# A change to a kernel

A Trainium2 kernel in Tile. Each change is traced through the code before it is run; then its result is given, and at the end why.

## The inputs

From the reference program:

~~~python
D_MODEL = 1024
BATCH = 1
SEQ = 1024
DEPTH = 2
CHUNK = 64
PAST_CHUNKS = 8
BAND = (PAST_CHUNKS + 1) * CHUNK
PAD = PAST_CHUNKS * CHUNK
N_LAYERS_A = DEPTH // 2
N_LAYERS_B = DEPTH - N_LAYERS_A
HEAD_DIM = 64
A_HEADS = D_MODEL // HEAD_DIM
A_WIDTH = A_HEADS * HEAD_DIM
MAX_REL = 128
B_HEADS = D_MODEL // (2 * HEAD_DIM)
B_WIDTH = B_HEADS * 2 * HEAD_DIM
ROT_DIM = HEAD_DIM // 4
ROPE_THETA = 500000.0
Q_BLOCK = 128
RMS_EPS = 1e-6
NEG_INF = -1e30
kernel_name = "yoco_chunked_relpos_diff_attention_trunk"
_drawn_inputs = setup_inputs
def setup_inputs(seed: int = 0) -> dict:
    key = jax.random.key(seed)
    ks = jax.random.split(key, 20)
    f32 = jnp.float32
    nrm = lambda k, shp, s: jax.random.normal(k, shp, f32) * s
    x = jax.random.normal(ks[0], (BATCH, SEQ, D_MODEL), f32)
    offset = jax.random.randint(ks[1], (BATCH, 1), 0, 64, dtype=jnp.int32) * CHUNK
    positions = (offset + jnp.arange(SEQ, dtype=jnp.int32)[None, :]).astype(jnp.int32)
    return {
        "x": x,
        "positions": positions,
        "a_norm_pre": 1.0 + nrm(ks[2], (N_LAYERS_A, D_MODEL), 0.01),
        "a_w_in": nrm(ks[3], (N_LAYERS_A, D_MODEL, 4 * A_WIDTH), D_MODEL ** -0.5),
        "a_rel_bias": nrm(ks[4], (N_LAYERS_A, A_HEADS, 2 * MAX_REL + 1), 0.5),
        "a_w_out": nrm(ks[5], (N_LAYERS_A, A_WIDTH, D_MODEL), A_WIDTH ** -0.5),
        "a_norm_post": 1.0 + nrm(ks[6], (N_LAYERS_A, D_MODEL), 0.01),
        "kv_norm": 1.0 + nrm(ks[7], (D_MODEL,), 0.01),
        "kv_w": nrm(ks[8], (D_MODEL, 2 * B_WIDTH), D_MODEL ** -0.5),
        "b_norm_pre": 1.0 + nrm(ks[9], (N_LAYERS_B, D_MODEL), 0.01),
        "b_w_in": nrm(ks[10], (N_LAYERS_B, D_MODEL, 2 * B_WIDTH), D_MODEL ** -0.5),
        "b_lambda_q1": nrm(ks[11], (N_LAYERS_B, HEAD_DIM), 0.1),
        "b_lambda_k1": nrm(ks[12], (N_LAYERS_B, HEAD_DIM), 0.1),
        "b_lambda_q2": nrm(ks[13], (N_LAYERS_B, HEAD_DIM), 0.1),
        "b_lambda_k2": nrm(ks[14], (N_LAYERS_B, HEAD_DIM), 0.1),
        "b_subln": 1.0 + nrm(ks[15], (N_LAYERS_B, 2 * HEAD_DIM), 0.01),
        "b_w_out": nrm(ks[16], (N_LAYERS_B, B_WIDTH, D_MODEL), B_WIDTH ** -0.5),
        "b_norm_post": 1.0 + nrm(ks[17], (N_LAYERS_B, D_MODEL), 0.01),
    }
def setup_inputs(seed=0):
    import zlib
    import numpy as np
    out = dict(_drawn_inputs(seed))
    spreads = {}
    factors = {'a_norm_pre': 3.009,
     'a_norm_post': 5.557,
     'kv_norm': 7.52,
     'b_norm_pre': 7.511,
     'b_subln': 8.0,
     'b_norm_post': 8.0}
    for name, (base, spread) in spreads.items():
        noise = np.random.default_rng([zlib.crc32(name.encode()), seed]).standard_normal(out[name].shape)
        drawn = base * np.exp(spread * noise) if base else spread * noise
        out[name] = __import__('jax').numpy.asarray(drawn.astype(out[name].dtype))
    for name, factor in factors.items():
        out[name] = (out[name] * factor).astype(out[name].dtype)
    return out
~~~

## The kernel

This version passes the check below. Parts that the changes do not touch are left out, as marked.

~~~python
import heapq
import math
from collections import defaultdict
from contextlib import ExitStack
import concourse.bass as bass
import concourse.tile as tile
from concourse import mybir
from concourse.masks import make_identity
from concourse._compat import with_exitstack
F32 = mybir.dt.float32
F32R = mybir.dt.float32r
BF16 = mybir.dt.bfloat16
I32 = mybir.dt.int32
AF = mybir.ActivationFunctionType
ALU = mybir.AluOpType
AX = mybir.AxisListType
PSUM = bass.MemoryType.PSUM
DRAM = bass.MemoryType.DRAM
S = 1024
D = 1024
P = 128
NT = S // P
NC = D // P
AH = 16
# ... lines 25 to 42 left out
def bcast_rows(ap, n):
    return ap.broadcast_to([P, n])
class Ticks:
    def __init__(self):
        self.pos = self.seq = 0
        self.pre = defaultdict(list)
        self.post = defaultdict(list)
        self.filler = None
    def at(self, t, fn):
        self.pre[max(t, self.pos)].append(fn)
    def after(self, t, fn, rank=1):
        self._put(max(t, self.pos), fn, rank)
    def later(self, k, fn, rank=1):
        self._put(self.pos + k, fn, rank)
    def _put(self, t, fn, rank):
        self.seq += 1
        heapq.heappush(self.post[t], (rank, self.seq, fn))
    def tick(self, n):
        todo = self.pre[self.pos]
        while todo:
            todo.pop(0)()
        more = False
        if self.filler is not None:
            for _ in range(n):
                if next(self.filler, self) is self:
                    self.filler = None
                    break
            more = self.filler is not None
        todo = self.post[self.pos]
        while todo:
            heapq.heappop(todo)[2]()
        self.pos += 1
        return more
    def run(self, n, per):
        for _ in range(n):
            self.tick(per)
    def drain(self, per):
        while self.tick(per):
# ... lines 81 to 95 stand in the diff
    w_in_a, w_kv, w_in_b = a_w_in, kv_w, b_w_in
    w_out_a = a_w_out[0].rearrange("(c p) n -> p c n", p=P)
    w_out_b = b_w_out[0].rearrange("(c p) n -> p c n", p=P)
    rel = a_rel_rev[0]
    cp = ctx.enter_context(tc.tile_pool(name="const", bufs=1))
    mp = ctx.enter_context(tc.tile_pool(name="main", bufs=2))
    dp = ctx.enter_context(tc.tile_pool(name="scratch", bufs=1, space=DRAM))
    psS = ctx.enter_context(tc.tile_pool(name="psS", bufs=1, space=PSUM))
    psP = ctx.enter_context(tc.tile_pool(name="psP", bufs=2, space=PSUM))
# ... lines 105 to 112 stand in the diff
    trig = dp.tile([3, 8, S], F32, name="trig")
    wcut = [dp.tile([P, 2, D], F32, name=f"wcut{k}") for k in range(32)]
    R1 = cp.tile([P, 16, 1024], F32R, name="R1")
    ident = cp.tile([P, P], F32, name="ident")
    mhalf = cp.tile([P, 1], F32, name="mhalf")
    mone = cp.tile([P, 1], F32, name="mone")
    halfpi = cp.tile([P, 1], F32, name="halfpi")
    def st():
        return mp.tile([P, 1], F32, tag="st", name="st", bufs=20)
    def acc_tile():
        return psP.tile([P, 512], F32, tag="pp", name="acc")
    def tp_tile():
        return psT.tile([P, 512], F32, tag="tp", name="tp")
    def av_tile():
        return psV.tile([P, 512], F32, tag="av", name="av")
    def transpose(dst, src):
        T.transpose(dst, src, ident)
    def inverse(a):
        r = st()
        G.tensor_tensor(out=r, in0=a, in1=mone, op=ALU.pow)
        return r
    def rstd_of(sums, n):
        r = st()
        if len(sums) == 2:
            G.tensor_scalar(out=r, in0=sums[0], scalar1=sums[1], scalar2=1.0 / n, op0=ALU.add, op1=ALU.mult)
            G.tensor_scalar(out=r, in0=r, scalar1=1.0, scalar2=EPS, op0=ALU.mult, op1=ALU.add)
        else:
            G.tensor_scalar(out=r, in0=sums[0], scalar1=1.0 / n, scalar2=EPS, op0=ALU.mult, op1=ALU.add)
        G.tensor_tensor(out=r, in0=r, in1=mhalf, op=ALU.pow)
        return r
    def sumsq(src, dump):
        ss = st()
        A.activation(dump, src, AF.Square, accum_out=ss)
        return ss
    def hi_of(src, hi):
        A.copy(out=hi, in_=src)
    def lo_of(src, hi, lo):
        V.tensor_tensor(out=lo, in0=src, in1=hi.bitcast(F32), op=ALU.subtract)
    def w_tile(name):
        return mp.tile([P, NC, P], F32R, tag="w", name=name, bufs=6)
# ... lines 153 to 159 left out
    class Weights:
        def __init__(self, specs):
            self.specs, self.raw, self.cut = specs, {}, {}
        def load(self, k, queue=adma):
            if k < len(self.specs) and k not in self.raw:
                view, n = self.specs[k]
                self.raw[k] = w_tile("wst").bitcast(F32)
                queue(out=self.raw[k], in_=view[n])
# ... lines 168 to 172 left out
    class Prepared:
        def __init__(self, specs):
            self.specs, self.cut, self.begun = specs, {}, set()
        def prepare(self, k):
            view, n, gain = self.specs[k]
            w = mp.tile([P, D], F32, tag="h", name="w", bufs=4)
            w3 = w.rearrange("p (c n) -> p c n", n=P)
            adma(out=w3, in_=view[n])
            def cut():
                hi = mp.tile([P, D], F32, tag="h", name="wh", bufs=4)
# ... lines 183 to 187 left out
                K.later(4, lambda: [dma(out=wcut[k][:, 0, :], in_=hi), dma(out=wcut[k][:, 1, :], in_=w)])
            def scaled(half):
                c = slice(half * 4, half * 4 + 4)
                G.tensor_tensor(out=w3[:, c, :], in0=w3[:, c, :],
                                in1=gain[:, c].unsqueeze(2).broadcast_to([P, 4, P]), op=ALU.mult)
# ... lines 193 to 195 left out
        def load(self, k, queue=adma):
# ... lines 197 to 202 left out
        def split(self, k):
            self.begun.add(k)
            self.load(k + 1)
    def mm_group(w, xT, bank):
        hi, lo = w
        acc = bank()
        for c in range(NC):
            T.matmul(acc, lhsT=hi[:, c, :], rhs=xT(0, c), start=(c == 0), stop=False)
            yield acc
            T.matmul(acc, lhsT=hi[:, c, :], rhs=xT(1, c), start=False, stop=False)
            yield acc
            T.matmul(acc, lhsT=lo[:, c, :], rhs=xT(0, c), start=False, stop=(c == NC - 1))
            yield acc
    ORDER = ((0, 0), (1, 0), (0, 1), (1, 1), (2, 0), (3, 0), (2, 1), (3, 1))
    def proj_stream(W, xT, done, slow, pair=False):
        seq = [(u, kind, half) for u in range(8) for kind, half in ORDER]
        if pair:
            yield from mm_pair(W, xT(0), done)
        for n, (u, kind, half) in enumerate(seq):
            if pair and n < 2:
                continue
            m = 0
            spare = pair and u == 0 and kind < 2
            for acc in mm_group(W.cut[4 * u + kind], xT(half), tp_tile if spare else acc_tile):
                m += 1
                if m == 2 and n + 1 < len(seq):
                    k = 4 * seq[n + 1][0] + seq[n + 1][1]
                    if not W.ready(k):
                        W.split(k)
                if m == 24:
                    done(u, kind, half, acc)
                yield
                if n >= 61 and m % slow == 0:
                    yield
    def mm_pair(W, xT, done):
        accs = [acc_tile(), acc_tile()]
        for c in range(NC):
            for kind in range(2):
                hi, lo = W.cut[kind]
                for w, l in ((hi, 0), (hi, 1), (lo, 0)):
                    last = c == NC - 1 and w is lo
                    T.matmul(accs[kind], lhsT=w[:, c, :], rhs=xT(l, c), start=(c == 0 and w is hi and l == 0), stop=last)
                    if last:
                        done(0, kind, 0, accs[kind])
                    yield
    pcol = cp.tile([P, 8], I32, name="pcol")
# ... lines 249 to 256 stand in the diff
    raw, nat = {}, {}
    def raw_load(k):
        raw[k] = (mp if k < 4 else lp).tile([P, 2, 512], F32, tag="h" if k < 4 else "s", name="raw", bufs=4)
        c = 2 * (k % 4)
        dma(out=raw[k], in_=xT[:, c:c + 2, (k // 4) * 512:(k // 4 + 1) * 512])
    def nat_load(t):
        if t % 4 == 3:
            nat[t] = mp.tile([P, D], F32, tag="gbc", name="nat", bufs=1)
        else:
            nat[t] = lp.tile([P, D], F32, tag="bb", name="nat", bufs=3)
        dma(out=nat[t], in_=x2[t * P:(t + 1) * P, :])
    WA = Weights([(w_in_a, kc * NC + u) for u in range(8) for kc in (1, 0, 2, 3)])
# ... lines 269 to 276 stand in the diff
    G.memset(mone, -1.0)
    G.memset(halfpi, 0.5 * math.pi)
    frame = cp.tile([P, 8], I32, name="frame")
    G.iota(frame, pattern=[[1, 8]], base=0, channel_multiplier=8)
    ph = cp.tile([P, 8], I32, name="ph")
    pl = cp.tile([P, 8], I32, name="pl")
    p0h = cp.tile([P, 2], I32, name="p0h")
    dh = cp.tile([P, 8], F32, name="dh")
    dl = cp.tile([P, 8], F32, name="dl")
    p0f = cp.tile([P, 2], F32, name="p0f")
    fr = cp.tile([P, 8], F32, name="fr")
    dev = cp.tile([P, 1], F32, name="dev")
    V.tensor_scalar(out=ph, in0=pcol, scalar1=16, scalar2=None, op0=ALU.arith_shift_right)
    V.tensor_scalar(out=pl, in0=pcol, scalar1=65535, scalar2=None, op0=ALU.bitwise_and)
    V.tensor_scalar(out=p0h[:, 0:1], in0=p0, scalar1=16, scalar2=None, op0=ALU.arith_shift_right)
    V.tensor_scalar(out=p0h[:, 1:2], in0=p0, scalar1=65535, scalar2=None, op0=ALU.bitwise_and)
    V.tensor_copy(out=p0f, in_=p0h)
    V.tensor_copy(out=fr, in_=frame)
    V.tensor_copy(out=dh, in_=ph)
    V.tensor_copy(out=dl, in_=pl)
    V.tensor_scalar(out=dh, in0=dh, scalar1=p0f[:, 0:1], scalar2=65536.0, op0=ALU.subtract, op1=ALU.mult)
    V.scalar_tensor_tensor(out=dl, in0=dl, scalar=p0f[:, 1:2], in1=fr, op0=ALU.subtract, op1=ALU.subtract)
    V.tensor_tensor(out=dl, in0=dl, in1=dh, op=ALU.add)
    V.tensor_tensor(out=dl, in0=dl, in1=dl, op=ALU.mult)
    V.tensor_reduce(out=dev, in_=dl, axis=AX.X, op=ALU.max)
    fps = tp_tile()
    transpose(fps[0:1, 0:P], dev)
    flf = cp.tile([1, 1], F32, name="flf")
    fli = cp.tile([1, 1], I32, name="fli")
# ... lines 306 to 314 stand in the diff
            A.activation(R1[:, (k // 4) * 8 + c, 0:512], raw[k][:, j, :], AF.Copy, scale=gcol[:, c:c + 1])
    def raw_lo(k):
        for j in range(2):
            c = 2 * (k % 4) + j
            r = R1[:, (k // 4) * 8 + c, :]
            V.scalar_tensor_tensor(out=r[:, 512:1024], in0=raw[k][:, j, :], scalar=gcol[:, c:c + 1],
                                   in1=r[:, 0:512].bitcast(F32), op0=ALU.mult, op1=ALU.subtract)
    def w_now(k):
        hi, lo = w_tile("whi"), w_tile("wlo")
        for j in range(2):
            c = slice(j * 4, j * 4 + 4)
            hi_of(WA.raw[k][:, c, :], hi[:, c, :])
            lo_of(WA.raw[k][:, c, :], hi[:, c, :], lo[:, c, :])
        WA.cut[k] = (hi, lo)
    w_now(0)
    raw_hi(0)
    raw_lo(0)
    w_now(1)
    warm = tp_tile()
    for k in range(12):
        transpose(warm[:, (k % 4) * P:(k % 4 + 1) * P], ident)
    flag = nc.values_load(fli[0:1, 0:1], min_val=0, max_val=1)
    with tc.tile_pool(name="general", bufs=1) as gp, tc.If(flag > 0, preferred_fallthrough_block=False):
        general_bias(nc, tc, gp, positions, rel, bias_t)
    rp = ctx.enter_context(tc.tile_pool(name="resident", bufs=1))
# ... lines 340 to 386 stand in the diff
    def uT(R):
        return lambda half: lambda hl, c: R[:, half * 8 + c, hl * 512:(hl + 1) * 512]
    def transposed(u, cg, dst, spare=False):
        pt = acc_tile() if spare else tp_tile()
        for k in range(4):
            c = cg * 4 + k
            transpose(pt[:, k * P:(k + 1) * P], u[:, c * P:(c + 1) * P])
        pv = pt.rearrange("p (c n) -> p c n", n=P)
        K.later(0, lambda: hi_of(pv, dst(0, cg)), 0)
        K.later(1, lambda: lo_of(pv, dst(0, cg), dst(1, cg)), 0)
    rs, rcol = {}, {}
    def stat(t):
        rcol[t] = rstd_of([sumsq(nat[t], nat[t])], D)
    def row_scale(half):
        rb = lp.tile([P, 512], F32, tag="px", name="rb", bufs=3)
        rs[half] = lp.tile([P, 512], F32, tag=f"sw{half}", name="rs", bufs=1)
        for k in range(4):
            V.tensor_copy(out=rb[:, k * P:(k + 1) * P], in_=rcol[4 * half + k].broadcast_to([P, P]))
        def tr():
            pt = av_tile() if half else tp_tile()
            for k in range(4):
                transpose(pt[:, k * P:(k + 1) * P], rb[:, k * P:(k + 1) * P])
            K.later(0, lambda: A.copy(out=rs[half], in_=pt), 0)
        K.at(K.pos + 1, tr)
    def unscaled(acc, half, k):
        t = lp.tile([P, 512], F32, tag="px", name="t", bufs=3)
        K.later(k, lambda: V.tensor_tensor(out=t, in0=acc, in1=rs[half], op=ALU.mult), 0)
        return t
    def slots_of(R):
        def qq(half, head):
            return R[:, half * 8 + head, :].rearrange("p (l n) -> p l n", l=2)
        def ks(par):
            return R[:, par * 8 + 2:par * 8 + 4, :]
        def vv(par, half):
            return R[:, par * 8 + 4 + half, :].rearrange("p (b n) -> p b n", b=4)
# ... lines 422 to 430 left out
    def split_q(src, qq, half, k):
        def lo():
            for m in range(2):
# ... lines 434 to 436 left out
                dma(out=q[o].bitcast(F32), in_=q[r].bitcast(F32))
# ... lines 438 to 454 left out
    def v_copy(acc):
        vt = lp.tile([P, 512], F32, tag="px", name="vt", bufs=3)
        K.later(0, lambda: A.copy(out=vt, in_=acc))
        return vt
    def v_tokens(vt, view, hi, lo):
        def tr():
# ... lines 461 to 463 left out
            pv = view(pt)
            K.later(0, lambda: hi_of(pv, hi))
            K.later(1, lambda: lo_of(pv, hi, lo))
        K.at(K.pos + 2, tr)
    def gate(acc, gl, half=None):
        th = lp.tile([P, 512], F32, tag="px", name="th", bufs=3)
        g = lp.tile([P, 512], F32, tag="g", name="g", bufs=2)
        gl.append(g)
        k = 0
        if half is not None:
            K.later(0, lambda acc=acc: V.tensor_tensor(out=g, in0=acc, in1=rs[half], op=ALU.mult), 0)
            acc, k = g, 1
        K.later(k, lambda: A.activation(th, acc, AF.Tanh, scale=0.5))
        K.later(k + 1, lambda: V.scalar_tensor_tensor(out=g, in0=th, scalar=1.0, in1=acc, op0=ALU.add, op1=ALU.mult))
    def store(dst, u, ot):
        dma(out=dst[u * P:(u + 1) * P, :], in_=ot)
# ... lines 480 to 482 left out
    def doneA(u, kind, half, acc):
        par = u % 2
        k = max(0, RS[half] + kind - K.pos) if u == 0 and kind < 2 else 0
# ... lines 486 to 495 left out
    def qk(qq, ks, head, i, j0):
        sp = psS.tile([P, 1024], F32, tag="sp", name="sp")
# ... lines 498 to 500 left out
        for a, b in ((c0, min(512, c0 + w)), (512, c0 + w)):
            for l in range(2):
                if a < b:
                    T.matmul(sp[:, a:b], lhsT=q[:, l, (i % 4) * P:(i % 4 + 1) * P],
# ... lines 505 to 507 left out
    def scores(sp, add, w):
        s = lp.tile([P, 1024], F32, tag="s", name="s", bufs=4)
        mx = st()
        V.tensor_tensor_reduce(out=s[:, 0:w], in0=sp, in1=add, op0=ALU.add,
# ... lines 512 to 523 left out
    def attA_pair(u, par, pr, hh, t0):
        i0, i1 = 2 * pr, 2 * pr + 1
        sm = {}
        def head(i, t):
# ... lines 528 to 530 left out
            def load():
                bt = lp.tile([P, 1024], F32, tag="bb", name="bt", bufs=3)
                dma(out=bt[:, 640 - w:640],
                    in_=bias_t[2 * u + hh, bass.ds(flag * (i - NT) + NT, 1)]
# ... lines 535 to 541 left out
            def ex():
# ... lines 543 to 545 left out
                G.tensor_scalar(out=s[:, 0:w], in0=s[:, 0:w], scalar1=r, scalar2=0.5,
                                op0=ALU.mult, op1=ALU.mult)
            K.after(t - 6, load)
            K.at(t, mm)
            K.after(t, red, 1)
            K.after(t + 1, ex, 1)
# ... lines 552 to 565 left out
        def batch(b, grp, t):
            def tr():
# ... lines 568 to 577 left out
                K.at(K.pos + (4 if u < 7 else 3), lambda: av(pt))
            def av(pt):
# ... lines 580 to 583 left out
                for n_, (j, iis) in enumerate(grp):
# ... lines 585 to 588 left out
                    for l in range(2):
                        T.matmul(acc[:, o0:o0 + n], lhsT=vvA(par, j // 4)[:, j % 4, hh * P:(hh + 1) * P],
# ... lines 591 to 596 left out
        def combine(acc):
            tt = lp.tile([P, 256], F32, tag="o", name="tt", bufs=3)
            ot = lp.tile([P, 256], F32, tag="o", name="ot", bufs=3)
# ... lines 600 to 603 left out
            def c2():
                V.tensor_tensor(out=ot[0:64, :], in0=acc[0:64, 0:256], in1=tt[0:64, :], op=ALU.add)
                V.tensor_tensor(out=ot[64:128, :], in0=acc[64:128, 256:512], in1=tt[64:128, :], op=ALU.add)
            def c3():
                G.tensor_tensor(out=ot, in0=ot, in1=g, op=ALU.mult)
# ... lines 609 to 612 left out
        for b, grp in enumerate(groups):
            batch(b, grp, t0 + (8, 9, 11)[b])
    def wout(view, R, n, k):
        def chunks(c):
            cs = slice(n * 512, (n + 1) * 512)
            w = mp.tile([P, 2, 512], F32, tag="h", name="w", bufs=4)
            adma(out=w, in_=view[:, c:c + 2, cs])
# ... lines 620 to 623 left out
        for c in range(0, NC, 2):
            K.after(k + (3, 2)[n] * (c // 2), lambda c=c: chunks(c))
    stored = defaultdict(int)
    class OutTiles:
        def __init__(self, src):
            self.src, self.raw, self.cut = src, {}, {}
        def load(self, t):
            if t < NT:
# ... lines 632 to 634 left out
                dma(out=o, in_=src.rearrange("(c p) n -> p c n", p=P)[:, :, (t % 2) * P:(t % 2 + 1) * P])
                self.raw[t] = o
        def split(self, t):
            o = self.raw[t]
            hi, lo = w_tile("ohi"), w_tile("olo")
            G.tensor_scalar(out=hi, in0=o, scalar1=1.0, scalar2=1.0, op0=ALU.mult, op1=ALU.mult)
            K.later(1, lambda: lo_of(o, hi, lo), 2)
            self.cut[t] = (hi, lo)
    OUT = [(0, 0), (1, 0), (0, 1), (1, 1)] + [(t, n) for t in range(2, NT) for n in range(2)]
    def out_stream(O, R, gpost, res, dst, more):
        ys, fin = {}, {}
        for gi, (t, n) in enumerate(OUT):
# ... lines 647 to 650 left out
            for c in range(NC):
                for lhs, l in ((hi, 0), (hi, 1), (lo, 0)):
                    T.matmul(y, lhsT=lhs[:, c, :], rhs=R[:, n * 8 + c, l * 512:(l + 1) * 512],
                             start=(m == 0), stop=(m == 23))
                    m += 1
                    if m == 2:
                        if gi + 1 < len(OUT) and OUT[gi + 1][0] not in O.cut:
                            O.split(OUT[gi + 1][0])
                        if n == 1:
                            h = mp.tile([P, D], F32, tag="h", name="hres", bufs=4)
                            dma(out=h, in_=res(t))
                            fin[t] = h
                    if m == 4 and gi + 2 < len(OUT) and OUT[gi + 2][0] not in O.raw:
                        O.load(OUT[gi + 2][0])
                    if m == 24:
                        ys[t, n] = scaled(y, gpost[0][:, n * 512:(n + 1) * 512])
                        if n == 1:
                            finish(t, ys[t, 0], ys[t, 1], fin[t], dst(t), more)
                    yield
    def scaled(y, g):
        yg = lp.tile([P, 512], F32, tag="px", name="yg", bufs=3)
        dump = lp.tile([P, 512], F32, tag="px", name="dump", bufs=3)
        ss = sumsq(y, dump)
        V.tensor_tensor(out=yg, in0=y, in1=g, op=ALU.mult)
        return yg, ss
    def finish(t, first, second, h, dst, more):
        def a():
            r = rstd_of([first[1], second[1]], D)
            def b(n):
                cs = slice(n * 512, (n + 1) * 512)
                V.scalar_tensor_tensor(out=h[:, cs], in0=(first, second)[n][0], scalar=r, in1=h[:, cs],
                                       op0=ALU.mult, op1=ALU.add)
                dma(out=dst[:, cs], in_=h[:, cs])
            K.later(1, lambda: [b(0), b(1)], 0)
            if more is not None:
# ... lines 686 to 698 stand in the diff
        def madd(m, c):
            return lambda: V.scalar_tensor_tensor(out=ang, in0=m, scalar=-c, in1=ang, op0=ALU.mult, op1=ALU.add)
        def put(k, t):
            dma(out=trig[k].rearrange("f (c n) -> (f c) n", c=16), in_=t)
        todo = [lambda: V.tensor_copy(out=ang, in_=ang.bitcast(I32)), ts(ang, ang, fq, None, ALU.mult)]
        for rnd in range(2):
            todo.append(ts(n, ang, INV2PI, RMAGIC, ALU.mult, ALU.add))
            todo.append(ts(n, n, -RMAGIC, None, ALU.add))
            if rnd == 0:
                todo.append(ts(na, n, 1.0 / 512.0, RMAGIC, ALU.mult, ALU.add))
                todo.append(ts(na, na, -RMAGIC, 512.0, ALU.add, ALU.mult))
                todo.append(lambda: V.tensor_tensor(out=n, in0=n, in1=na, op=ALU.subtract))
            for c in TWO_PI_PARTS:
                if rnd == 0:
                    todo.append(madd(na, c))
                todo.append(madd(n, c))
        todo.append(ts(ang, ang, math.pi, -math.pi, ALU.min, ALU.max))
# ... lines 716 to 728 stand in the diff
            rot[nm] = lp.tile([P, S], F32, tag="bb", name=nm, bufs=3)
            G.memset(rot[nm], 1.0 - k)
            for m in (0, 8, 64, 72):
                dma(out=rot[nm][m:m + 8, :], in_=trig[0 if k == 0 else 1 + (m % 64 == 0)])
        rot["mask"] = mask = lp.tile([P, S], BF16, tag="mask", name="mask", bufs=1)
        G.memset(mask, 0.0)
        G.memset(mask[0:64, S - 64:S], NEG)
        for k in range(2):
            rot[k] = lp.tile([P, 512], F32, tag=f"sw{k}", name=f"sw{k}", bufs=1)
            G.memset(rot[k], 0.0)
    swc = [0]
    def rope(acc, half, then):
        cs = slice(half * 512, (half + 1) * 512)
        xs = lp.tile([P, 512], F32, tag="px", name="xs", bufs=3)
        w = rot[swc[0] % 2]
        swc[0] += 1
        def a():
            A.copy(out=xs, in_=acc)
            for m in (0, 64):
                dma(out=w[m:m + 8, :], in_=xs[m + 8:m + 16, :])
                dma(out=w[m + 8:m + 16, :], in_=xs[m:m + 8, :])
        K.later(0, a)
        K.later(2, lambda: G.tensor_tensor(out=xs, in0=xs, in1=rot["cos"][:, cs], op=ALU.mult))
        K.later(3, lambda: G.tensor_tensor(out=w, in0=w, in1=rot["sin"][:, cs], op=ALU.mult))
        K.later(6, lambda: V.tensor_tensor(out=xs, in0=xs, in1=w, op=ALU.add))
        then(xs, 6 + 1)
    def doneB(u, kind, half, acc):
        par = u % 2
        if kind == 0:
            rope(acc, half, lambda xs, k: split_k(xs, ksB(par)[:, :, half * 512:half * 512 + 512], k))
        elif kind == 2:
            v = vvB(par, half).rearrange("p b (l n) -> p b l n", l=2)
            v_tokens(v_copy(acc), lambda pt: pt.rearrange("p (b n) -> p b n", b=4), v[:, :, 0, :], v[:, :, 1, :])
        elif kind == 1:
            rope(acc, half, lambda xs, k: split_q(xs, qqB, half, k))
        else:
            gate(acc, gB[u])
    def attB(u, base):
        par = u % 2
        for i in range(NT):
            attB_block(u, par, i, base + 6 * i + (max(0, 4 - i) if u == 0 else 0))
    def attB_block(u, par, i, t0):
        w = (i + 1) * P
        cell = {}
        def part(m, t):
            def mm():
                cell["sp"] = qk(qqB, ksB(par), m, i, 0)
            def red():
                cell[m] = scores(cell["sp"], rot["mask"][:, S - w:S], w)
# ... lines 778 to 780 left out
            K.after(t, red, 0)
            K.after(t + 1, ex, 1)
        def norm():
            cell["r0"] = inverse(cell[0, "sum"])
        def mix():
# ... lines 786 to 789 left out
            V.tensor_scalar(out=cell["nc"], in0=cell[0, "sum"], scalar1=r1, scalar2=nlam,
                            op0=ALU.mult, op1=ALU.mult)
            V.scalar_tensor_tensor(out=s0[:, 0:w], in0=s1[:, 0:w], scalar=cell["nc"], in1=s0[:, 0:w],
                                   op0=ALU.mult, op1=ALU.add)
        part(0, t0)
        part(1, t0 + 3)
        K.after(t0 + 5, norm)
        K.after(t0 + 6, mix, 1)
        nbat = (i + 4) // 4
        def batch(b, t):
            j0 = 4 * b
            nb = min(4, i + 1 - j0)
            def tr():
# ... lines 803 to 809 left out
                K.at(K.pos + 4, lambda: av(pt))
            def av(pt):
# ... lines 812 to 815 left out
                for k in range(nb):
                    for l in range(2):
                        n = 256 - l * P
                        T.matmul(acc[:, 0:n], lhsT=pt[:, l, k * P:(k + 1) * P], rhs=vvB(par, b)[:, k, 0:n],
# ... lines 820 to 823 left out
        def close(acc):
            tt = lp.tile([P, 256], F32, tag="o", name="tt", bufs=3)
            r0 = cell["r0"]
            def c2():
                V.scalar_tensor_tensor(out=tt[:, 0:P], in0=acc[:, 0:P], scalar=r0, in1=tt[:, 0:P],
                                       op0=ALU.mult, op1=ALU.add)
            def c3():
                cell["r"] = rstd_of([sumsq(tt[:, 0:P], tt[:, P:256])], P)
            def c4():
                V.tensor_scalar(out=tt[:, P:256], in0=tt[:, 0:P], scalar1=cell["r"], scalar2=None, op0=ALU.mult)
# ... lines 834 to 839 left out
            def c6():
                pr = i // 2
                ot = lp.tile([P, 256], F32, tag="o", name="ot", bufs=3)
                V.scalar_tensor_tensor(out=ot, in0=avs["o"][:, 0:256], scalar=sub,
                                       in1=gB[u][pr // 2][:, (pr % 2) * 256:(pr % 2 + 1) * 256],
                                       op0=ALU.mult, op1=ALU.mult)
                store(otB[pr], u, ot)
            K.later(0, lambda: A.activation(tt[:, 0:P], acc[:, P:256], AF.Copy, scale=r0), 0)
            K.later(1, c2, 0)
            K.later(2, c3)
            K.later(4, c4)
            K.at(K.pos + 7, c5)
        for b in range(nbat):
            batch(b, t0 + 8 + 1 * b)
    gpost = {}
    def load_gpost(src):
        g = mp.tile([P, D], F32, tag="gbc", name="gbc", bufs=1)
        dma(out=g, in_=src.broadcast_to([P, D]))
        gpost[0] = g
    def next_norm(t, h):
        z = mp.tile([P, D], F32, tag="h", name="z", bufs=4)
        r = rstd_of([sumsq(h, z)], D)
        K.later(1, lambda: A.activation(z, h, AF.Copy, scale=r))
        for cg in range(2):
            K.at(K.pos + (6 + cg if t == NT - 1 else 8 + 2 * cg), lambda cg=cg: transposed(z, cg, uT_dst(R2, t)))
    WB = Prepared([(w, off + u, gn) for u in range(8)
                   for w, off, gn in ((w_kv, 0, kvg), (w_in_b, 0, bng), (w_kv, NC, kvg), (w_in_b, NC, bng))])
    OA, OB = OutTiles(otA), OutTiles(otB)
    def tile_of(ap):
        return lambda t: ap[t * P:(t + 1) * P, :]
    FILL = 4
    out_a = START + 390
    start_b = out_a + 96
    out_b = start_b + 393
    def program():
        yield from proj_stream(WA, uT(R1), doneA, 3, True)
# ... lines 876 to 921 stand in the diff
        wout(w, R, 1, t0 - 2)
        K.after(t0 - lead, lambda O=O: O.load(0))
        K.after(t0 - lead + 1, lambda O=O: O.load(1))
        K.after(t0 - 3, lambda O=O: O.split(0))
    K.filler = program()
    K.drain(FILL)
    K.run(20, 0)
def general_bias(nc, tc, gp, positions, rel, bias_t):
    V = nc.vector
    dma = nc.scalar.dma_start
    kk = gp.tile([P, S], I32, name="kk")
    k2 = gp.tile([P, S], I32, name="k2")
    kh = gp.tile([P, 512 + S], F32, name="kh")
    kl = gp.tile([P, 512 + S], F32, name="kl")
    qi = gp.tile([P, 24], I32, name="qi")
    ph = gp.tile([P, NT], F32, name="ph")
    pl = gp.tile([P, NT], F32, name="pl")
    idx = gp.tile([P, 640], F32, name="idx")
    msk = gp.tile([P, 640], F32, name="msk")
    cnt = gp.tile([P, 1], F32, name="cnt")
    acc = gp.tile([P, 8, 640], F32, name="acc")
    tab = gp.tile([P, AH, NREL], F32, name="tab")
    dma(out=kk, in_=positions.broadcast_to([P, S]))
    dma(out=tab, in_=rel.unsqueeze(0).broadcast_to([P, AH, NREL]))
    dma(out=qi[:, 0:8], in_=positions.rearrange("o (i p) -> p (o i)", p=P))
    for k in (kh, kl):
        V.memset(k[:, 0:512], 0.0)
    V.tensor_scalar(out=k2, in0=kk, scalar1=16, scalar2=None, op0=ALU.arith_shift_right)
    V.tensor_copy(out=kh[:, 512:512 + S], in_=k2)
    V.tensor_scalar(out=k2, in0=kk, scalar1=65535, scalar2=None, op0=ALU.bitwise_and)
    V.tensor_copy(out=kl[:, 512:512 + S], in_=k2)
    V.tensor_scalar(out=qi[:, 8:16], in0=qi[:, 0:8], scalar1=16, scalar2=None, op0=ALU.arith_shift_right)
    V.tensor_scalar(out=qi[:, 16:24], in0=qi[:, 0:8], scalar1=65535, scalar2=None, op0=ALU.bitwise_and)
    V.tensor_copy(out=ph, in_=qi[:, 8:16])
    V.tensor_copy(out=pl, in_=qi[:, 16:24])
    with tc.For_i(0, NT, 1) as i:
        V.tensor_scalar(out=idx, in0=kh[:, bass.ds(i * P, 640)], scalar1=ph[:, bass.ds(i, 1)], scalar2=65536.0,
                        op0=ALU.subtract, op1=ALU.mult)
        V.scalar_tensor_tensor(out=idx, in0=kl[:, bass.ds(i * P, 640)], scalar=pl[:, bass.ds(i, 1)], in1=idx,
                               op0=ALU.subtract, op1=ALU.add)
        V.tensor_scalar(out=idx, in0=idx, scalar1=128.0, scalar2=-128.0, op0=ALU.min, op1=ALU.max)
        V.tensor_scalar(out=idx, in0=idx, scalar1=128.0, scalar2=None, op0=ALU.add)
        for h0 in (0, 8):
            V.memset(acc, 0.0)
            V.memset(cnt, 0.0)
            with tc.For_i(0, NREL, 1) as t:
                V.tensor_scalar(out=msk, in0=idx, scalar1=cnt, scalar2=8.0, op0=ALU.is_equal, op1=ALU.mult)
                V.tensor_scalar(out=cnt, in0=cnt, scalar1=1.0, scalar2=None, op0=ALU.add)
                for h in range(8):
                    V.scalar_tensor_tensor(out=acc[:, h, :], in0=msk, scalar=tab[:, h0 + h, bass.ds(t, 1)],
                                           in1=acc[:, h, :], op0=ALU.mult, op1=ALU.add)
            V.memset(acc[64:128, :, 0:64], NEG)
# ... lines 974 to 981 stand in the diff
    return np.repeat(inv, 16).reshape(P, 1)
def kernel(**inputs):
    import numpy as np
    import concourse.bacc as bacc
    from concourse.bass_utils import run_bass_kernel_spmd
    nc = bacc.Bacc("TRN2", target_bir_lowering=False, num_devices=1, dynamic_dma_scratch_size=1024)
    arrays, args = {}, []
    def add(name, a):
        a = np.ascontiguousarray(a)
        arrays[f"in_{name}_dram"] = a
        args.append(nc.dram_tensor(f"in_{name}_dram", a.shape, mybir.dt.from_np(a.dtype), kind="ExternalInput").ap())
    for name in _INS:
        a = np.asarray(inputs[name])
        if name == "a_rel_bias":
            a = a[:, :, ::-1]
        if name == "a_norm_pre":
            a = a.reshape(NC, P).T
# ... lines 999 to 1006 stand in the diff
    r = run_bass_kernel_spmd(nc, [arrays], core_ids=[0])
    return r.results[0]["out_0_dram"]
~~~

## The check

Each version is built for the chip and then run in the instruction-level simulator with its race detector on. The run must end, and the outputs must be finite and agree with the reference within bounds. A version can fail by a data race, a semaphore race, a deadlock, NaN or inf, wrong values, a read of memory that it has not written, or a refusal by the build. The simulator fills memory that was never written with NaN and refuses most reads of bytes that still belong to an earlier tile. Tile gives a tile its slot at its first write; tiles of one tag take their slots in the order in which the code first writes them, while other ready work may be reordered; a deadlock over slots is found when the kernel is built. The race detector takes semaphore waits and drains, with what follows from them, as order. Queue order serves between TensorE's matmuls and transposes, except in the row-tile case below; on another engine it does not order a compute instruction's write after an earlier compute instruction's read, whatever the distance. It also counts as data races, when nothing orders them, two engines on one PSUM bank and 32-partition quadrant, reads included; two matmuls from different row tiles of one tiling mode into one bank and quadrant; and two Pool instructions in which different Q7 cores both read or both write the same 16 partitions, the cores being counted from each operand's start partition. A wait on an engine's compute instruction covers its earlier compute instructions. Most reads of SBUF or PSUM bytes last written under another tensor's name are refused, padding included.

## Change 1, to the kernel above

~~~diff
--- before.py
+++ after.py
@@ -81,15 +81,14 @@
             pass
 @with_exitstack
 def trunk(ctx, tc, x, positions, a_norm_pre, a_w_in, a_rel_rev, a_w_out, a_norm_post,
-          kv_norm, kv_w, b_norm_pre, b_w_in, lq1, lk1, lq2, lk2, b_subln, b_w_out,
-          b_norm_post, rope_freq, x_t, out):
+          kv_w, b_w_in, b_w_out, b_norm_post, x_t, rel_rows, small, angles, out):
     nc = tc.nc
     V, A, G, T = nc.vector, nc.scalar, nc.gpsimd, nc.tensor
     dma = nc.sync.dma_start
     adma = nc.scalar.dma_start
     K = Ticks()
     START = 5
-    RS = (START + 16, START + 27)
+    RS = (START + 19, START + 28)
     x2 = x[0]
     xT = x_t.rearrange("(c p) n -> p c n", p=P)
     o2 = out[0]
@@ -105,8 +104,6 @@
     psT = ctx.enter_context(tc.tile_pool(name="psT", bufs=3, space=PSUM))
     psV = ctx.enter_context(tc.tile_pool(name="psV", bufs=1, space=PSUM))
     bias_t = dp.tile([AH, NT + 1, P, 640], F32, name="bias_t")
-    rev = dp.tile([AH, 383], F32, name="rev")
-    skew = [dp.tile([P * 383], F32, name=f"skew{h}") for h in range(AH)]
     otA = [dp.tile([D, 256], F32, name=f"otA{p}") for p in range(4)]
     otB = [dp.tile([D, 256], F32, name=f"otB{p}") for p in range(4)]
     hsc = [dp.tile([P, D], F32, name=f"hsc{t}") for t in range(NT)]
@@ -249,8 +246,6 @@
     p0 = cp.tile([P, 1], I32, name="p0")
     dma(out=pcol, in_=positions.rearrange("o (p j) -> p (o j)", j=8))
     adma(out=p0, in_=positions[:, 0:1].broadcast_to([P, 1]))
-    rr = cp.tile([AH, 383], F32, name="rr")
-    adma(out=rr[:, 127:383], in_=rel[:, 0:256])
     gcol = cp.tile([P, NC], F32, name="gcol")
     adma(out=gcol, in_=a_norm_pre)
     lp = ctx.enter_context(tc.tile_pool(name="late", bufs=2))
@@ -269,8 +264,9 @@
     WA.load(0, dma)
     raw_load(0)
     WA.load(1, dma)
-    for k in range(1, 4):
+    for k in range(1, 5):
         raw_load(k)
+    nat_load(0)
     make_identity(nc, ident)
     ctx.enter_context(tc.manual_schedule())
     G.memset(mhalf, -0.5)
@@ -306,9 +302,6 @@
     V.tensor_reduce(out=flf, in_=fps[0:1, 0:P], axis=AX.X, op=ALU.max)
     V.tensor_scalar(out=flf, in0=flf, scalar1=1.0, scalar2=None, op0=ALU.min)
     V.tensor_copy(out=fli, in_=flf)
-    V.tensor_scalar(out=rr[:, 127:383], in0=rr[:, 127:383], scalar1=8.0, scalar2=None, op0=ALU.mult)
-    V.tensor_copy(out=rr[:, 0:127], in_=rr[:, 127:128].broadcast_to([AH, 127]))
-    dma(out=rev, in_=rr)
     def raw_hi(k):
         for j in range(2):
             c = 2 * (k % 4) + j
@@ -340,47 +333,26 @@
     R2 = rp.tile([P, 16, 1024], F32R, name="R2")
     lsum = cp.tile([P, 2], F32, name="lsum")
     nlam = cp.tile([P, 1], F32, name="nlam")
-    sub = cp.tile([P, 1], F32, name="sub")
-    kvg = cp.tile([P, NC], F32, name="kvg")
-    bng = cp.tile([P, NC], F32, name="bng")
-    fq = cp.tile([P, 1], F32, name="fq")
+    consts = cp.tile([P, 2 + 2 * NC], F32, name="consts")
+    sub, fq, kvg, bng = consts[:, 0:1], consts[:, 1:2], consts[:, 2:2 + NC], consts[:, 2 + NC:2 + 2 * NC]
     cells = {}
-    def small_loads():
-        lt = lp.tile([P, 512], F32, tag="g", name="lt", bufs=2)
-        cells["lv"] = lv = lt[:, 0:256].rearrange("p (k n) -> p k n", n=64)
-        cells["lprod"] = lt[:, 256:384].rearrange("p (k n) -> p k n", n=64)
-        for k, a in enumerate((lq1, lk1, lq2, lk2)):
-            dma(out=lv[:, k, :], in_=a.broadcast_to([P, 64]))
-        dma(out=sub, in_=b_subln.rearrange("o p -> p o"))
-        dma(out=kvg, in_=kv_norm.rearrange("(c p) -> p c", p=P))
-        dma(out=bng, in_=b_norm_pre[0].rearrange("(c p) -> p c", p=P))
-        dma(out=fq, in_=rope_freq)
-    def small_work():
-        lv, lprod = cells["lv"], cells["lprod"]
-        V.tensor_tensor(out=lprod, in0=lv[:, 0::2, :], in1=lv[:, 1::2, :], op=ALU.mult)
-        V.tensor_reduce(out=lsum, in_=lprod, axis=AX.X, op=ALU.add)
+    def small_work(lv):
+        V.tensor_tensor(out=lv[:, 0::2, :], in0=lv[:, 0::2, :], in1=lv[:, 1::2, :], op=ALU.mult)
+        V.tensor_reduce(out=lsum, in_=lv[:, 0::2, :], axis=AX.X, op=ALU.add)
         A.activation(lsum, lsum, AF.Exp)
         V.tensor_scalar(out=nlam, in0=lsum[:, 1:2], scalar1=lsum[:, 0:1], scalar2=-LAM_INIT,
                         op0=ALU.subtract, op1=ALU.add)
         V.tensor_scalar(out=sub, in0=sub, scalar1=0.5 * (1.0 - LAM_INIT), scalar2=None, op0=ALU.mult)
-    def bias_skew(h):
-        dma(out=skew[h].rearrange("(o p x) -> o p x", o=1, x=383),
-            in_=rev[h:h + 1].unsqueeze(1).broadcast_to([1, P, 383]))
-    def bias_build(h, k):
-        def part1():
-            b = mp.tile([P, D], F32, tag="h", name="b", bufs=4)
-            dma(out=b[:, 384:640], in_=skew[h][127:127 + P * 382].rearrange("(p x) -> p x", x=382)[:, 0:256])
-            K.after(START + 10 if h < 2 else K.pos + 7, lambda: part2(b))
-        def part2(b):
+    def bias_build(h):
+        b = mp.tile([P, D], F32, tag="h", name="b", bufs=4)
+        dma(out=b[:, 384:640], in_=rel_rows[h][127:127 + P * 382].rearrange("(p x) -> p x", x=382)[:, 0:256])
+        def work():
+            V.tensor_scalar(out=b[:, 384:640], in0=b[:, 384:640], scalar1=8.0, scalar2=None, op0=ALU.mult)
             V.tensor_copy(out=b[:, 0:384], in_=b[:, 384:385].broadcast_to([P, 384]))
             V.memset(b[64:128, 0:64], NEG)
             V.memset(b[0:64, 576:640], NEG)
-            dma(out=bias_t[h, NT], in_=b[:, 0:640])
-        if h < 2:
-            part1()
-        else:
-            K.later(k, lambda: bias_skew(h))
-            K.later(k + 4, part1)
+            K.later(4 if h < 2 else 0, lambda: dma(out=bias_t[h, NT], in_=b[:, 0:640]))
+        K.after(START + 9 if h < 2 else K.pos + 7, work)
     def uT_dst(R, t):
         half, k = t // 4, (t % 4) * P
         return lambda hl, cg: R[:, half * 8 + cg * 4:half * 8 + cg * 4 + 4, hl * 512 + k:hl * 512 + k + P]
@@ -686,13 +658,12 @@
                 K.later(2 if t == NT - 1 else 5, lambda: more(t, h))
         K.later(0, a)
     def trig_load():
-        tmp = lp.tile([P, 512], F32, tag="mask", name="tmp", bufs=1)
-        ang, n, na = (tmp[:, k * 64:(k + 1) * 64] for k in range(3))
-        for f in range(8):
-            dma(out=ang.bitcast(I32)[f * 16:(f + 1) * 16, :], in_=positions.rearrange("o (c n) -> (o c) n", c=16))
-        cells["trig"] = ang, n, na
+        cells["trig"] = tmp = lp.tile([P, 512], F32, tag="mask", name="tmp", bufs=1)
+        dma(out=tmp.bitcast(I32)[:, 0:320], in_=angles)
     def trig_work():
-        ang, n, na = cells["trig"]
+        tmp = cells["trig"]
+        ang, n, na = tmp[:, 0:64], tmp[:, 320:384], tmp[:, 384:448]
+        lv = tmp[:, 64:320].rearrange("p (k n) -> p k n", n=64)
         def ts(o, i, s1, s2, op0, op1=None):
             return lambda: V.tensor_scalar(out=o, in0=i, scalar1=s1, scalar2=s2, op0=op0,
                                            **({} if op1 is None else {"op1": op1}))
@@ -716,13 +687,14 @@
         todo.append(ts(n, ang, -1.0, None, ALU.mult))
         todo.append(lambda: V.tensor_tensor(out=n, in0=n, in1=ang, op=ALU.min))
         for k, f in enumerate(todo):
-            K.later(k // 5, f, 2)
+            K.later(k, f, 2)
         def sines():
             A.activation(n, n, AF.Sin, bias=halfpi, scale=1.0)
             A.activation(ang, ang, AF.Sin)
-            K.later(4, lambda: V.tensor_scalar(out=na, in0=ang, scalar1=-1.0, scalar2=None, op0=ALU.mult), 2)
-            K.later(6, lambda: [put(0, n), put(1, ang), put(2, na)])
-        K.later(len(todo) // 5 + 1, sines)
+            small_work(lv)
+            K.later(2, lambda: V.tensor_scalar(out=na, in0=ang, scalar1=-1.0, scalar2=None, op0=ALU.mult), 2)
+            K.later(4, lambda: [put(0, n), put(1, ang), put(2, na)])
+        K.later(len(todo) + 1, sines)
     rot = {}
     def layer_b_tiles():
         for k, nm in enumerate(("cos", "sin")):
@@ -876,46 +848,39 @@
         yield from out_stream(OA, R1, gpost, tile_of(x2), lambda t: hsc[t], next_norm)
         yield from proj_stream(WB, uT(R2), doneB, 2)
         yield from out_stream(OB, R2, gpost, lambda t: hsc[t], tile_of(o2), None)
-    for h in range(2):
-        bias_skew(h)
-    for t in range(3):
-        nat_load(t)
-    raw_load(4)
     for k in range(1, 4):
         raw_hi(k)
         raw_lo(k)
     K.pos = START
     for h in range(2):
-        bias_build(h, 0)
-    nat_load(3)
-    for k in range(5, 8):
-        raw_load(k)
+        bias_build(h)
+    for k in range(3):
+        nat_load(k + 1)
+        raw_load(k + 5)
     WA.load(2, dma)
-    small_loads()
-    trig_load()
-    for t, k in enumerate((5, 6, 8, 11, 18, 20, 21, 23)):
-        K.after(START + k, lambda t=t: stat(t))
-    for t, k in zip(range(4, 8), (6, 7, 9, 12)):
-        K.after(START + k, lambda t=t: nat_load(t))
-    for k in range(4, 8):
-        t = START + (9, 12, 14, 15)[k - 4]
-        K.after(t, lambda k=k: raw_hi(k))
-        K.after(t, lambda k=k: raw_lo(k))
+    dma(out=consts, in_=small)
+    for t, k in enumerate((8, 10, 12, 15, 18, 20, 21, 23)):
+        K.after(START + k, lambda t=t: stat(t), 0)
+    for t, k in zip(range(4, 8), (13, 14, 15, 18)):
+        K.after(START + k, lambda t=t: nat_load(t), 2)
+    for k, t in zip(range(4, 8), (7, 11, 13, 15)):
+        K.after(START + t, lambda k=k: raw_hi(k))
+        K.after(START + t, lambda k=k: raw_lo(k))
     for half in range(2):
-        K.after(RS[half] - 3, lambda half=half: row_scale(half), 0)
+        K.after(RS[half] - 3, lambda half=half: row_scale(half))
     for h in range(2, AH):
-        K.after(START + 48 * (h // 2) + 8 * (h % 2) - 12, lambda h=h: bias_build(h, 0))
+        K.after(START + 48 * (h // 2) + 8 * (h % 2) - 8, lambda h=h: bias_build(h))
     for u in range(8):
         attA(u, START + 48 * u + 24)
         attB(u, start_b + 48 * u + 24)
-    K.after(START + 22, small_work)
-    K.after(START + 16, trig_work)
+    K.after(out_a + 16, trig_load)
+    K.after(out_a + 22, trig_work)
     K.after(START + 40, lambda: load_gpost(a_norm_post))
     K.after(start_b + 40, lambda: load_gpost(b_norm_post))
     for k in range(32):
         K.after(START + 30 + 21 * k // 2, lambda k=k: WB.prepare(k))
     K.after(start_b - 14, lambda: WB.load(0))
-    K.after(start_b - 40, layer_b_tiles)
+    K.after(start_b - 30, layer_b_tiles)
     K.after(start_b - 11, lambda: WB.split(0))
     for O, w, R, t0, lead in ((OA, w_out_a, R1, out_a, 6), (OB, w_out_b, R2, out_b, 7)):
         wout(w, R, 0, t0 - 19)
@@ -974,8 +939,8 @@
             V.memset(acc[0:64, :, 576:640], NEG)
             dma(out=bias_t[h0:h0 + 8, bass.ds(i, 1)].rearrange("h o p c -> (o p) h c"), in_=acc)
 _INS = ["x", "positions", "a_norm_pre", "a_w_in", "a_rel_bias", "a_w_out", "a_norm_post",
-        "kv_norm", "kv_w", "b_norm_pre", "b_w_in", "b_lambda_q1", "b_lambda_k1",
-        "b_lambda_q2", "b_lambda_k2", "b_subln", "b_w_out", "b_norm_post"]
+        "kv_w", "b_w_in", "b_w_out", "b_norm_post"]
+_LAMBDA = ("b_lambda_q1", "b_lambda_k1", "b_lambda_q2", "b_lambda_k2")
 def _rope_constants():
     import numpy as np
     inv = np.power(np.float32(500000.0), -np.arange(8, dtype=np.float32) * np.float32(2.0) / np.float32(16)).astype(np.float32)
@@ -999,8 +964,16 @@
         if name in ("a_w_in", "kv_w", "b_w_in"):
             a = a.reshape(NC, P, -1, P).transpose(2, 1, 0, 3)
         add(name, a)
-    add("rope_freq", _rope_constants())
     add("x_t", np.asarray(inputs["x"])[0].T)
+    rel = np.asarray(inputs["a_rel_bias"])[0][:, ::-1]
+    rows = np.concatenate([np.repeat(rel[:, 0:1], 127, axis=1), rel[:, 0:256]], axis=1)
+    add("rel_rows", np.tile(rows, (1, P)))
+    add("small", np.concatenate([np.asarray(inputs["b_subln"]).reshape(P, 1), _rope_constants(),
+                                 np.asarray(inputs["kv_norm"]).reshape(NC, P).T,
+                                 np.asarray(inputs["b_norm_pre"]).reshape(NC, P).T], axis=1))
+    lam = np.concatenate([np.asarray(inputs[k]).reshape(1, 64) for k in _LAMBDA], axis=1)
+    add("angles", np.concatenate([np.tile(np.asarray(inputs["positions"]).reshape(16, 64), (8, 1)),
+                                  np.tile(np.ascontiguousarray(lam).view(np.int32), (P, 1))], axis=1))
     args.append(nc.dram_tensor("out_0_dram", (1, S, D), F32, kind="ExternalOutput").ap())
     with tile.TileContext(nc) as tc:
         trunk(tc, *args)
~~~

### Trace

1. The diff, in order.
- Signature: the small parameters go; `rel_rows, small, angles` come. `RS` goes from +16/+27 to +19/+28.
- DRAM tiles `rev` and `skew`, and the SBUF tile `rr`, go.
- `raw_load(4)` (tag "s") and `nat_load(0)` (tag "bb") move ahead of `make_identity`.
- `sub, fq, kvg, bng` become column slices of `consts` [P,18].
- `small_work(lv)` works in place. `bias_build` reads `rel_rows` directly and multiplies by 8 on VectorE.
- `trig_load` is one DMA of [P,320] I32 into the "mask" tile; trig work runs one operation per tick and calls `small_work`.
- The schedule of `stat`, `nat_load`, `raw_hi`/`raw_lo`, `row_scale`, `bias_build`, trig and `layer_b_tiles` moves.
- The host builds three arrays.

2. Arguments. `_INS` now gives x, positions, a_norm_pre, a_w_in, a_rel_bias, a_w_out, a_norm_post, kv_w, b_w_in, b_w_out, b_norm_post, then x_t, rel_rows, small, angles, out. The signature has the same order. The printed code has no remaining use of a removed name.

3. Are the bias values the same? `rows` is 127 copies of `rel[:,0]` plus 256 columns, so 383 wide, and tiled 128 times it is 49024. The slice ends at 127+48896 = 49023, in bounds. Row p, column x has flat index 127+382p+x = 383p+(127−p+x), which is the old skew. The factor 8 is applied to `b[:, 384:640]` before `b[:, 384:385]` is broadcast, so columns 0:384 are scaled too, and the NEG memsets come after. All 640 columns are written before the store.

4. Is `bias_t[h, NT]` written before it is read? For h = 0, 1, `work` is at START+9 and the store at START+13. `attA(0, START + 24)` loads `bt` with `K.after(t - 6, load)`, so from START+18 at the earliest if t starts at its base; the body of `attA` is left out. For h = 2 the build is at START+40 and the store at +47; h = 3 gives +48 and +55; u = 1 has base START+72, loads from +66. Last, h = 15: START+336+8−8 = +336, store +343, against base +360 and loads from +354. Each store comes first in code order, so Tile records the dependence.

5. Tag "h" (4 slots): `raw[0..3]`, then b0 and b1. Their loads at START wait for `raw_hi`/`raw_lo` 0 and 1, which are emitted earlier. The b tiles end with the store at +13. `WB.prepare(0)` comes at +30. No wait points at later work.

6. Do the half-1 chunks arrive before the matmuls? `mm_pair` emits 8·2·3 = 48 matmuls, 12 ticks at FILL 4. Half 1 starts at START+12, chunk c at matmul 48+3c. Chunk 0 is at tick 12 (`raw_hi(4)` at 7). Chunk 2 is matmul 54, tick 13 (k=5 at 11). Chunk 4 is matmul 60, tick 15 (k=6 at 13). Chunk 6 is matmul 66, tick 16 (k=7 at 15). `raw_hi` and `raw_lo` run in the post part, so 15 precedes the filler of 16. This closes with one tick to spare.

7. Tags "bb" and "gbc". nat0..2 hold three "bb" slots, nat3 the one "gbc" slot. `stat` 0..3 are at +8, +10, +12, +15; loads 4..7 at +13, +14, +15, +18. nat4 takes the slot freed at 8, nat5 at 10, nat6 at 12, nat7 (gbc) after `stat(3)` at 15. `stat(4..7)` at 18, 20, 21, 23 follow their loads in code. The first three `bt` loads, from +18, wait for slots that `stat(4)` to `stat(6)` free, whose inputs sit earlier on the sync queue, and the activations run on ScalarE. `load_gpost` at +40 follows `stat(7)`. Could the sync queue block itself? No load there waits for an instruction that itself needs a later sync DMA.

8. `row_scale` and `RS`. `row_scale(0)` at +16 needs `rcol[0..3]`; the last is made at +15. `row_scale(1)` at +25 needs `stat(7)` at +23. Losing rank 0 therefore costs nothing. `tr` runs at +17 and +26, and `A.copy(out=rs[half], in_=pt)` in the same ticks' post part. The first `unscaled` reads are at +19/+20 and +28/+29, after the writes.

9. PSUM holding. The first accumulators (2 "pp" slots) are read at +19 and +20; the next `acc_tile` group is matmul 96, tick +24. The two spare groups use `tp_tile` from +12 and +18 and are read at +28 and +29. With 3 "tp" slots the transpose at +17 has the third, and half 1 uses `av_tile`. First `v_tokens` follow the (2,0) group, done at about +30, so no printed use needs a fourth slot.

10. "px" (3 slots) in first-write order: rb0 at 16, t at 19, t at 20, rb1 at 25, t at 28, t at 29, next at about 30. rb1 can take rb0's slot, freed by the transposes at 17. The later t tiles take the slots of those written nine ticks before. Part of `split_q` is left out. Its product is needed by `attA` from +24 at the earliest and its source is written at +20; the exact step cannot be read, so some risk remains.

11. `consts`. The host puts b_subln in column 0, rope frequency in 1, kv_norm in 2:10, b_norm_pre in 10:18, matching the slices. All are fp32. The DMA is issued before tick START; the first gain use is `WB.prepare(0)` at +30. The in-place scaling of `sub` touches column 0 only and runs once. The [P,1] slices are legal pointer scalars.

12. `angles`. positions as [16,64] tiled 8 times puts row c at partition f·16+c, which agrees with `np.repeat(inv, 16)`. The four lambdas take 256 int32 columns, so 320 in all. `lv = tmp[:, 64:320]`, `n` 320:384, `na` 384:448 are disjoint within 512. `n` and `na` are written before they are read. `lv[:, 0::2]` is q1, q2 and `1::2` is k1, k2; the exact overlay of output on input is elementwise safe, and the reduce reads the product afterwards with Tile's wait.

13. Trig timing. With p parts in `TWO_PI_PARTS` (its value is left out) `todo` has 12+3p entries: 21 for p = 3. Work starts at out_a+22; for p = 3, sines would be at +44, the negation at +46, `put` at +48. `layer_b_tiles` is at start_b−30 = out_a+66, so even p = 6 (puts at +57) precedes the `trig` reads. `ang` goes through the whole reduction in order; one operation per tick keeps the sequence.

14. The "mask" slot (bufs=1). `tmp` has 512 fp32 = 2048 bytes, the bf16 mask [P,1024] the same. `mask` is first written at out_a+66, after the last read of `tmp` by `small_work` and `put`. Could the memset deadlock? Those readers are all emitted earlier. `nlam` and `sub` are set near out_a+44, before layer B attention at start_b+24 = out_a+120. The `rope` at about start_b+6 follows the rot tiles.

15. Early `nat_load(0)` and `raw_load(4)`: `lp`, `raw` and `nat` exist by then, and their tags have free slots. SBUF loses `rr` and the four padded constants and gains the smaller `consts` [P,18], so no space sum is needed.

16. Weighing. No fault is established. The riskiest new accesses are the half-1 chunk reads, closed by `zip(range(4, 8), (7, 11, 13, 15))` with the post part of +15 before matmul 66, and the later q/k of the first head, where lines are left out. The forecast is that the version passes.

Verdict before the run: it passes the check (chance of passing: 84 in 100).

### Result

The version passed the check. It also gave the right result on a Trainium2 chip.

## Why change 1 passed

A near version deadlocked:

~~~text
DeadlockException: Deadlock detected!
Tile b_5712 (needed by I-5713, InstDMACopy from kernel.py::348) is waiting for a slot of tag 'h' of pool 'main' (bufs=4); all of that tag's slots are held by b_5587, w_5554, w_5702, wh_5665.
Tile sp_5879 (needed by I-5880, InstMatmult from kernel.py::476) is waiting for a slot of tag 'sp' (without tag= or offset=, a tile's tag is its name) of pool 'psS' (bufs=1); all of that tag's slots are held by sp_5812.
If the tiles on a line above must be live at the same time, raise bufs= for their tag or give some of them another tag.
  line 978, in kernel: with tile.TileContext(nc) as tc:
~~~

From that version to this one:

~~~diff
--- before.py
+++ after.py
@@ -353,5 +353,5 @@
             V.memset(b[0:64, 576:640], NEG)
             K.later(4 if h < 2 else 0, lambda: dma(out=bias_t[h, NT], in_=b[:, 0:640]))
-        K.after(START + 9 if h < 2 else K.pos + 8, work)
+        K.after(START + 9 if h < 2 else K.pos + 7, work)
     def uT_dst(R, t):
         half, k = t // 4, (t % 4) * P
@@ -860,9 +860,9 @@
     WA.load(2, dma)
     dma(out=consts, in_=small)
-    for t, k in enumerate((8, 10, 12, 15, 19, 20, 21, 23)):
-        K.after(START + k, lambda t=t: stat(t))
+    for t, k in enumerate((8, 10, 12, 15, 18, 20, 21, 23)):
+        K.after(START + k, lambda t=t: stat(t), 0)
     for t, k in zip(range(4, 8), (13, 14, 15, 18)):
         K.after(START + k, lambda t=t: nat_load(t), 2)
-    for k, t in zip(range(4, 8), (7, 11, 14, 16)):
+    for k, t in zip(range(4, 8), (7, 11, 13, 15)):
         K.after(START + t, lambda k=k: raw_hi(k))
         K.after(START + t, lambda k=k: raw_lo(k))
@@ -870,5 +870,5 @@
         K.after(RS[half] - 3, lambda half=half: row_scale(half))
     for h in range(2, AH):
-        K.after(START + 48 * (h // 2) + 8 * (h % 2) - 9, lambda h=h: bias_build(h))
+        K.after(START + 48 * (h // 2) + 8 * (h % 2) - 8, lambda h=h: bias_build(h))
     for u in range(8):
         attA(u, START + 48 * u + 24)
~~~

The place where the near version broke is tag "h" (4 slots) under the reworked `bias_build`. A `b` tile gives up its slot only after its store, and loads and stores share the sync queue through `dma`.

Here an even head 2m builds at START+48m−8. `K.after(START + 9 if h < 2 else K.pos + 7, work)` puts its work and store at START+48m−1. The odd head loads at START+48m, one tick later, behind that store.

In the near version the even head builds at START+48m−9 and its work falls at START+48m−1, exactly the tick of the odd head's load. Both have rank 1, so `Ticks` pops the lower sequence number. The odd load was registered at set-up and the work only when the even head was built. The load of the new `b` therefore goes first and needs a slot whose release stands behind it on the sync queue.

The message shows this: `b_5712` waits while `b_5587`, `w_5554`, `w_5702` and `wh_5665` hold all four slots. That these two are an even and an odd head, and that `sp_5879` is a knock-on, is likely; the message does not name the heads. The deciding rules are the code's tick order and the message's slot count.

The trace in hindsight. The forecast was right. The "one tick to spare" of step 6 is the bare gap: a write in the post part of +16, where the near version has `raw_hi(7)`, would come after matmul 66. Step 4 came closest: it works out h = 2 stored at "+47" and h = 3 built at "+48", the one-tick gap that decides the case, but uses it only for the DRAM dependence. Step 5 counts tag "h" for the start alone and never runs the later heads, whose `b` tiles share the four slots with the `w` and `wh` of `Prepared`. Step 16 therefore ranks other accesses as riskiest. Steps 4 and 10 rested on left-out lines (`attA`, `split_q`); the pass settles those doubts for the simulator, and the separate chip run gave the right result.

To carry over. When a change retimes tiles of one tag whose loads and stores share a DMA queue, check, for every later pair as well as the first, whether the next tile's load is issued before the previous tile's releasing store, including ties within one tick.
